# A change to a kernel

A Trainium2 kernel in Tile. Each change is traced through the code before it is run; then its result is given, and at the end why.

## The reference

~~~python
import math
import jax, jax.numpy as jnp
from jax import lax
import numpy as np
D_MODEL = 1024
BATCH = 1
SEQ = 1024
DEPTH = 1
D_SSM = D_MODEL
SSM_GROUP = 16
N_GROUPS = D_SSM // SSM_GROUP
STATE = 64
N_DIR = 2
DT_MIN = 1e-3
DT_MAX = 1e-1
D_CONV = D_MODEL
CONV_W = 3
EPS = 1e-6
SPLIT_SIZES = (D_SSM, D_SSM, D_CONV, D_CONV, D_CONV, D_CONV, D_MODEL, D_MODEL)
D_IN_PROJ = sum(SPLIT_SIZES)
kernel_name = "hybrid_s5_shortconv_gated_block"
def rmsnorm(x, g):
    xf = x.astype(jnp.float32)
    xf = xf * lax.rsqrt(jnp.mean(xf * xf, axis=-1, keepdims=True) + EPS)
    return (xf * g.astype(jnp.float32)).astype(x.dtype)
def cmul(ar, ai, br, bi):
    return ar * br - ai * bi, ar * bi + ai * br
def s5_scan(u, lam_re, lam_im, log_dt, b_re, b_im, c_re, c_im, reverse):
    lam_re = lam_re.astype(jnp.float32)
    lam_im = lam_im.astype(jnp.float32)
    dt = jnp.exp(log_dt.astype(jnp.float32))[:, None]
    mag = jnp.exp(lam_re * dt)
    ab_re, ab_im = mag * jnp.cos(lam_im * dt), mag * jnp.sin(lam_im * dt)
    den = lam_re * lam_re + lam_im * lam_im
    nr, ni = ab_re - 1.0, ab_im
    coef_re = (nr * lam_re + ni * lam_im) / den
    coef_im = (ni * lam_re - nr * lam_im) / den
    bb_re, bb_im = cmul(coef_re[..., None], coef_im[..., None],
                        b_re.astype(jnp.float32), b_im.astype(jnp.float32))
    bu_re = jnp.einsum('blgh,gph->blgp', u, bb_re)
    bu_im = jnp.einsum('blgh,gph->blgp', u, bb_im)
    a_re = jnp.broadcast_to(ab_re, bu_re.shape)
    a_im = jnp.broadcast_to(ab_im, bu_re.shape)
    def combine(e1, e2):
        a1r, a1i, b1r, b1i = e1
        a2r, a2i, b2r, b2i = e2
        ar, ai = cmul(a2r, a2i, a1r, a1i)
        tr, ti = cmul(a2r, a2i, b1r, b1i)
        return ar, ai, tr + b2r, ti + b2i
    _, _, s_re, s_im = lax.associative_scan(combine, (a_re, a_im, bu_re, bu_im),
                                            axis=1, reverse=reverse)
    return (jnp.einsum('blgp,ghp->blgh', s_re, c_re.astype(jnp.float32))
            - jnp.einsum('blgp,ghp->blgh', s_im, c_im.astype(jnp.float32)))
def setup_inputs(seed: int = 0) -> dict:
    key = jax.random.key(seed)
    ks = jax.random.split(key, 20)
    f32 = jnp.float32
    x = jax.random.normal(ks[0], (BATCH, SEQ, D_MODEL), f32)
    norm_g = 1.0 + 0.02 * jax.random.normal(ks[1], (DEPTH, D_MODEL), f32)
    w_in = jax.random.normal(ks[2], (DEPTH, D_MODEL, D_IN_PROJ), f32) * D_MODEL ** -0.5
    n = jnp.arange(STATE, dtype=f32)
    lam_re = -0.5 + 0.01 * jax.random.normal(ks[3], (DEPTH, N_DIR, N_GROUPS, STATE), f32)
    lam_im = math.pi * n + 0.01 * jax.random.normal(ks[4], (DEPTH, N_DIR, N_GROUPS, STATE), f32)
    log_dt = jax.random.uniform(ks[5], (DEPTH, N_DIR, N_GROUPS), f32,
                                minval=math.log(DT_MIN), maxval=math.log(DT_MAX))
    b_scale = (2.0 * SSM_GROUP) ** -0.5
    c_scale = (2.0 * STATE) ** -0.5
    ssm_b_re = jax.random.normal(ks[6], (DEPTH, N_DIR, N_GROUPS, STATE, SSM_GROUP), f32) * b_scale
    ssm_b_im = jax.random.normal(ks[7], (DEPTH, N_DIR, N_GROUPS, STATE, SSM_GROUP), f32) * b_scale
    ssm_c_re = jax.random.normal(ks[8], (DEPTH, N_DIR, N_GROUPS, SSM_GROUP, STATE), f32) * c_scale
    ssm_c_im = jax.random.normal(ks[9], (DEPTH, N_DIR, N_GROUPS, SSM_GROUP, STATE), f32) * c_scale
    ssm_d = jax.random.normal(ks[10], (DEPTH, D_SSM), f32)
    w_glu = jax.random.normal(ks[11], (DEPTH, D_SSM, D_SSM), f32) * D_SSM ** -0.5
    conv_w = jax.random.normal(ks[12], (DEPTH, CONV_W, D_CONV), f32) * CONV_W ** -0.5
    conv_b = 0.01 * jax.random.normal(ks[13], (DEPTH, D_CONV), f32)
    w_branch_a = jax.random.normal(ks[14], (DEPTH, D_SSM, D_MODEL), f32) * D_SSM ** -0.5
    w_branch_b = jax.random.normal(ks[15], (DEPTH, D_CONV, D_MODEL), f32) * D_CONV ** -0.5
    w_out = jax.random.normal(ks[16], (DEPTH, D_MODEL, D_MODEL), f32) * D_MODEL ** -0.5
    final_g = 1.0 + 0.02 * jax.random.normal(ks[17], (D_MODEL,), f32)
    return {"x": x, "norm_g": norm_g, "w_in": w_in, "lam_re": lam_re, "lam_im": lam_im,
            "log_dt": log_dt, "ssm_b_re": ssm_b_re, "ssm_b_im": ssm_b_im,
            "ssm_c_re": ssm_c_re, "ssm_c_im": ssm_c_im, "ssm_d": ssm_d, "w_glu": w_glu,
            "conv_w": conv_w, "conv_b": conv_b, "w_branch_a": w_branch_a,
            "w_branch_b": w_branch_b, "w_out": w_out, "final_g": final_g}
def reference(x, norm_g, w_in, lam_re, lam_im, log_dt, ssm_b_re, ssm_b_im, ssm_c_re,
              ssm_c_im, ssm_d, w_glu, conv_w, conv_b, w_branch_a, w_branch_b, w_out,
              final_g):
    B, L, _ = x.shape
    split_idx = [int(i) for i in np.cumsum(np.array(SPLIT_SIZES))[:-1]]
    h = x
    for layer in range(DEPTH):
        xn = rmsnorm(h, norm_g[layer])
        proj = jnp.einsum('bld,de->ble', xn, w_in[layer])
        u, z_a, v, b_g, c_g, z_b, g_a, g_b = jnp.split(proj, split_idx, axis=-1)
        uf = u.astype(jnp.float32).reshape(B, L, N_GROUPS, SSM_GROUP)
        y = ssm_d[layer].astype(jnp.float32).reshape(N_GROUPS, SSM_GROUP) * uf
        for d in range(N_DIR):
            y = y + s5_scan(uf, lam_re[layer, d], lam_im[layer, d], log_dt[layer, d],
                            ssm_b_re[layer, d], ssm_b_im[layer, d],
                            ssm_c_re[layer, d], ssm_c_im[layer, d], reverse=(d == 1))
        y = jax.nn.gelu(y.reshape(B, L, D_SSM).astype(x.dtype))
        y = y * jax.nn.sigmoid(jnp.einsum('ble,ef->blf', y, w_glu[layer]))
        y_a = y * jax.nn.silu(z_a)
        cv = c_g * v
        pad = (CONV_W - 1) // 2
        cvp = jnp.pad(cv, ((0, 0), (pad, CONV_W - 1 - pad), (0, 0)))
        conv = conv_b[layer]
        for k in range(CONV_W):
            conv = conv + cvp[:, k:k + L] * conv_w[layer, k]
        y_b = b_g * conv * jax.nn.silu(z_b)
        o_a = jnp.einsum('ble,ed->bld', y_a, w_branch_a[layer])
        o_b = jnp.einsum('ble,ed->bld', y_b, w_branch_b[layer])
        merged = jax.nn.sigmoid(g_a) * o_a + jax.nn.sigmoid(g_b) * o_b
        h = h + jnp.einsum('bld,de->ble', merged, w_out[layer])
    return rmsnorm(h, final_g)
_drawn_inputs = setup_inputs
def setup_inputs(seed=0):
    import zlib
    import numpy as np
    out = dict(_drawn_inputs(seed))
    spreads = {}
    factors = {'norm_g': 4.155,
     'lam_re': 64.0,
     'lam_im': 47.576,
     'log_dt': 48.744,
     'ssm_b_re': 64.0,
     'ssm_b_im': 64.0,
     'ssm_c_re': 64.0,
     'ssm_c_im': 64.0,
     'conv_b': 64.0,
     'final_g': 23.699,
     'w_glu': 9.451}
    for name, (base, spread) in spreads.items():
        noise = np.random.default_rng([zlib.crc32(name.encode()), seed]).standard_normal(out[name].shape)
        drawn = base * np.exp(spread * noise) if base else spread * noise
        out[name] = __import__('jax').numpy.asarray(drawn.astype(out[name].dtype))
    for name, factor in factors.items():
        out[name] = (out[name] * factor).astype(out[name].dtype)
    return out
~~~

## The kernel

This version passes the check below. Parts that the changes do not touch are left out, as marked.

~~~python
import math
from contextlib import ExitStack
import concourse.bass as bass
import concourse.tile as tile
from concourse import mybir
from concourse.masks import make_identity
from concourse._compat import with_exitstack
F32 = mybir.dt.float32
F32R = mybir.dt.float32r
I32 = mybir.dt.int32
BF16 = mybir.dt.bfloat16
AF = mybir.ActivationFunctionType
ALU = mybir.AluOpType
PSUM = bass.MemoryType.PSUM
DRAM = bass.MemoryType.DRAM
EPS = 1e-6
NB = 4
MANUAL = {mybir.EngineType.DVE, mybir.EngineType.PE}
LOG2E = 1.4426950408889634
LN2_HI = 0.693359375
LN2_LO = -2.1219444005469057e-4
MAGIC = 12582912.0
def _pieces(x, n, bits=8):
    out = []
    for i in range(n):
        if i == n - 1:
            out.append(x)
            break
        e = math.frexp(x)[1]
        q = 2.0 ** (e - bits)
        p = math.trunc(x / q) * q
        out.append(p)
        x -= p
    return out
PIO2 = _pieces(math.pi / 2, 4) + [0.0]
PIO2[4] = 0.0
def bcast(ap, axis, n):
    shape = list(ap.shape)
    shape.insert(axis, n)
    return ap.unsqueeze(axis).to_broadcast(shape)
@with_exitstack
def block_kernel(
# ... lines 43 to 46 left out
):
    nc = tc.nc
    V, S, G = nc.vector, nc.scalar, nc.gpsimd
    P = 128
    D = 1024
    K = D // P
    T = 8
    NG = 64
    H = 16
    NQ = 4
    GQ = NG // NQ
    L = 8
    NL = P // L
    x_t = x[0].rearrange("(c t) d -> t c d", t=T)
    out_t = out[0].rearrange("(c t) d -> t c d", t=T)
    const = ctx.enter_context(tc.tile_pool(name="const", bufs=1))
    xnp = ctx.enter_context(tc.tile_pool(name="xnp", bufs=1))
    wp = ctx.enter_context(tc.tile_pool(name="wp", bufs=2))
    tp = ctx.enter_context(tc.tile_pool(name="tp", bufs=5))
    dram = ctx.enter_context(tc.tile_pool(name="dram", bufs=1, space=DRAM))
    mmp = ctx.enter_context(tc.tile_pool(name="mmp", bufs=4 - NB // 2, space=PSUM))
    bgp = ctx.enter_context(tc.tile_pool(name="bgp", bufs=NB, space=PSUM))
    def t4(name):
        return tp.tile([P, D], F32, tag="t4", name=name)
    def bank(name):
        return bgp.tile([P, 512], F32, tag="bg", name=name)
    def mm_tile(name):
        return mmp.tile([P, D], F32, tag="mm", name=name)
    def dtile(name, shape):
        return dram.tile(shape, F32, tag=name, name=name)
    ud = [dtile(f"ud{i}", [P, D]) for i in range(K)]
    yd = [dtile(f"yd{i}", [P, D]) for i in range(K)]
    ybd = [dtile(f"ybd{i}", [P, D]) for i in range(K)]
    bd = dtile("bd", [H, NG * 2 * P])
    pw = dtile("pw", [T, NG * 2 * P])
    zsd = [dtile(f"zsd{i}", [P, D]) for i in range(K)]
    zbd = [dtile(f"zbd{i}", [P, D]) for i in range(K)]
    ctd = dtile("ctd", [P, NG // 4 * 192])
    acd = dtile("acd", [P, NQ * L * 4 * GQ])
    gbd = [dtile(f"gbd{i}", [P, D]) for i in range(K)]
    gad = [dtile(f"gad{i}", [P, D]) for i in range(K)]
    ygd = [dtile(f"ygd{i}", [P, D]) for i in range(K)]
    ident = const.tile([P, P], F32, tag="ident", name="ident")
    make_identity(nc, ident)
    mhalf = const.tile([P, 1], F32, tag="mhalf", name="mhalf")
    G.memset(mhalf, -0.5)
    def load_w(w, name):
        raw = wp.tile([P, K, P], F32, tag="wraw", name=f"wr_{name}")
        nc.sync.dma_start(out=raw, in_=w.rearrange("(k p) e -> p k e", p=P))
        hi = wp.tile([P, K, P], F32R, tag="whi", name=f"wh_{name}")
        lo = wp.tile([P, K, P], F32R, tag="wlo", name=f"wl_{name}")
        S.copy(out=hi, in_=raw)
        V.tensor_tensor(out=lo, in0=raw, in1=hi.bitcast(F32), op=ALU.subtract)
        return hi, lo
    def product(w, rhi, rlo, name, by_half=False, w_pair=None, ks=tuple(range(K))):
        whi, wlo = w_pair or load_w(w, name)
        ps = mm_tile(f"ps_{name}")
        matmuls(ps, (whi, wlo), rhi, rlo, ks, by_half, ks[0], ks[-1])
        return ps
    def matmuls(ps, w, rhi, rlo, ks, by_half=False, first=0, last=K - 1):
        pairs = ((w[0], rhi), (w[0], rlo), (w[1], rhi))
        seq = [(k, i, h) for k in ks for i in range(3) for h in range(2)]
        if by_half:
            seq.sort(key=lambda s: s[2])
        for k, i, h in seq:
            l, r = pairs[i]
            nc.tensor.matmul(
                out=ps[:, 512 * h:512 * h + 512],
                lhsT=l[:, k, :],
                rhs=r[k][h] if isinstance(r[k], tuple) else r[k][:, 512 * h:512 * h + 512],
                start=(k == first and i == 0),
                stop=(k == last and i == 2),
            )
    def rstd(ss, pool, name, tagp):
        ms = pool.tile([P, 1], F32, tag=f"{tagp}ms", name=f"ms_{name}")
        V.tensor_scalar(out=ms, in0=ss, scalar1=1.0 / D, scalar2=EPS, op0=ALU.mult, op1=ALU.add)
        r0 = pool.tile([P, 1], F32, tag=f"{tagp}r0", name=f"r0_{name}")
        G.tensor_tensor(out=r0, in0=ms, in1=mhalf, op=ALU.pow)
        q = pool.tile([P, 1], F32, tag=f"{tagp}q", name=f"q_{name}")
        V.tensor_scalar(out=q, in0=r0, scalar1=r0, scalar2=ms, op0=ALU.mult, op1=ALU.mult)
        r1 = pool.tile([P, 1], F32, tag=f"{tagp}r", name=f"r_{name}")
        V.tensor_scalar(out=r1, in0=q, scalar1=-0.5, scalar2=1.5, op0=ALU.mult, op1=ALU.add)
        return r0, r1
    tabs = ctx.enter_context(ExitStack())
    tabp = tabs.enter_context(tc.tile_pool(name="tabp", bufs=1))
    Bt = tabp.tile([P, 2, NG + 1, H], F32, tag="Bt", name="Bt")
    Dk = tabp.tile([P, H], F32, tag="Dk", name="Dk")
    mask = tabp.tile([P, H], F32, tag="mask", name="mask")
    xnh = [xnp.tile([P, D], F32R, tag=f"A0_{k}", name=f"xnh{k}") for k in range(K)]
    xnl = [xnp.tile([P, D], F32R, tag=f"A1_{k}", name=f"xnl{k}") for k in range(K)]
    with ExitStack() as st:
        xp = st.enter_context(tc.tile_pool(name="xp", bufs=3))
        pp = st.enter_context(tc.tile_pool(name="pp", bufs=1))
        rows = pp.tile([40, P], F32, tag="rows", name="rows")
        xts = []
        for t in range(T):
            xt = t4(f"x{t}") if t < 5 else xp.tile([P, D], F32, tag="x", name=f"x{t}")
            xts.append(xt)
        ucol = lambda i: w_in[0][:, P * i:P * i + P]
        nc.sync.dma_start(out=xts[0], in_=x_t[0])
        nc.sync.dma_start(out=xts[1], in_=x_t[1])
# ... lines 148 to 156 left out
        cols = const.tile([P, 40], F32, tag="cols", name="cols")
        cps = bank("cps")
        nc.tensor.transpose(cps[:, 0:40], rows, ident[0:40, 0:40])
        S.copy(out=cols, in_=cps[:, 0:40])
        def normalise(t):
            junk = xp.tile([P, D], BF16, tag="junk", name=f"junk{t}", bufs=2)
            ss = xp.tile([P, 1], F32, tag="ss", name=f"ss{t}")
            S.activation(out=junk, in_=xts[t], func=AF.Square, accum_out=ss)
            r0, r1 = rstd(ss, xp, f"x{t}", "x")
            V.tensor_scalar(out=xts[t], in0=xts[t], scalar1=r0, scalar2=r1, op0=ALU.mult, op1=ALU.mult)
        def turn(ps, t, k):
            o = (t % 4) * P
            nc.tensor.transpose(ps[:, o:o + P], xts[t][:, P * k:P * k + P], ident)
        def keep(ps, h, k):
            hs = slice(512 * h, 512 * h + 512)
            S.activation(out=xnh[k][:, hs], in_=ps, func=AF.Copy, scale=cols[:, k:k + 1])
            V.scalar_tensor_tensor(out=xnl[k][:, hs], in0=ps, scalar=cols[:, k:k + 1],
                                   in1=xnh[k][:, hs].bitcast(F32), op0=ALU.mult, op1=ALU.subtract)
        pst = [bank(f"xt0_{k}") for k in range(NB)]
# ... lines 176 to 182 left out
        for k in range(6):
            keep(pst[k], 0, k)
        for k in (6, 7):
            b_ = bank(f"xt0_{k}")
            for t in range(4):
                turn(b_, t, k)
            keep(b_, 0, k)
        for t in range(4, T):
            normalise(t)
        for kg in range(0, K, NB):
# ... lines 193 to 196 left out
            for k in pst:
                keep(pst[k], 1, k)
        def project_u(i):
            ps = product(ucol(i), xnh, xnl, f"u{i}", by_half=(i < 2), w_pair=w_ahead.get(i))
            us = t4(f"us{i}")
            S.copy(out=us, in_=ps)
            nc.sync.dma_start(out=ud[i], in_=us)
        project_u(0)
        project_u(1)
        def small(name, dt=F32, n=P):
            return pp.tile([NG, n], dt, tag=name, name=name)
# ... lines 208 to 213 left out
        for ri, (b, c) in enumerate(((ssm_b_re, ssm_c_re), (ssm_b_im, ssm_c_im))):
            bt = pp.tile([NG, 2, NG, H], F32, tag=f"braw{ri}", name=f"braw{ri}")
            nc.sync.dma_start(out=bt.rearrange("g d p h -> g d (p h)"), in_=b[0].rearrange("d g p h -> g d (p h)"))
            braw.append(bt)
            ct = pp.tile([P, K, 2, NG], F32, tag=f"craw{ri}", name=f"craw{ri}")
            for d in range(2):
                nc.sync.dma_start(
                    out=ct[:, :, d, :],
                    in_=c[0, d].rearrange("(a g) h p -> (g h) a p", a=K))
            craw.append(ct)
        dpad = pp.tile([H, 4, 32], F32, tag="dpad", name="dpad")
        G.memset(dpad, 0.0)
        nc.sync.dma_start(out=dpad[:, :, 0:H], in_=ssm_d[0].rearrange("(q j h) -> q j h", j=4, h=H))
        def ts2(o, i, s1, s2, op0, op1):
            V.tensor_scalar(out=o, in0=i, scalar1=s1, scalar2=s2, op0=op0, op1=op1)
        def tt(o, a, b, op):
            V.tensor_tensor(out=o, in0=a, in1=b, op=op)
        def stt(o, a, s, b, op0, op1):
            V.scalar_tensor_tensor(out=o, in0=a, scalar=s, in1=b, op0=op0, op1=op1)
        def exp_of(xin, n, tg):
            xc, kk, r, pl = (small(f"{tg}{q}", n=n) for q in ("xc", "kk", "r", "pl"))
            e2 = small(f"{tg}e2", dt=I32, n=n)
            ts2(xc, xin, -200.0, 200.0, ALU.max, ALU.min)
            ts2(kk, xc, LOG2E, MAGIC, ALU.mult, ALU.add)
            ts2(kk, kk, MAGIC, -127.0, ALU.subtract, ALU.max)
            ts2(kk, kk, 128.0, 0.0, ALU.min, ALU.add)
            stt(r, kk, -LN2_HI, xc, ALU.mult, ALU.add)
            stt(r, kk, -LN2_LO, r, ALU.mult, ALU.add)
# ... lines 242 to 247 left out
            tt(pl, pl, e2.bitcast(F32), ALU.mult)
            return pl
        dt = exp_of(ldt, 2, "xd")
        dtb = dt.unsqueeze(2).to_broadcast([NG, 2, NG])
        v3 = lambda a: a.rearrange("g (d p) -> g d p", d=2)
        are, ang = small("are"), small("ang")
        tt(v3(are), v3(lr), dtb, ALU.mult)
# ... lines 255 to 305 left out
        V.reciprocal(out=den, in_=den)
# ... lines 307 to 318 left out
        Q = pp.tile([P, T + 1, 2, NG], F32, tag="Q", name="Q")
        cf = pp.tile([P, 2, NG], F32, tag="cf", name="cf")
        G.memset(Q[:, 0, 0, :], 1.0)
        G.memset(Q[:, 0, 1, :], 0.0)
        S.copy(out=Q[:, 1], in_=aps[:, 0:2 * NG].rearrange("p (r g) -> p r g", r=2))
        S.copy(out=cf, in_=aps[:, 2 * NG:4 * NG].rearrange("p (r g) -> p r g", r=2))
        qt1 = pp.tile([P, 4, NG], F32, tag="qt1", name="qt1")
        qt2 = pp.tile([P, 4, NG], F32, tag="qt2", name="qt2")
# ... lines 327 to 336 left out
        CE = pp.tile([P, NG // 4, 192], F32, tag="CE", name="CE")
        Ein = pp.tile([P, T, 2, NG], F32, tag="Ein", name="Ein")
        S.copy(out=Ein[0:NG], in_=Q[0:NG, T - 1::-1])
        S.copy(out=Ein[NG:P], in_=Q[NG:P, 0:T])
# ... lines 341 to 346 left out
        bt1 = pp.tile([P, 8, NG], F32, tag="bt1", name="bt1")
        bt2 = pp.tile([P, 8, NG], F32, tag="bt2", name="bt2")
# ... lines 349 to 364 left out
        R = pp.tile([P, L, 2, NG], F32, tag="R", name="R")
        S.copy(out=R[:, 0], in_=Q[:, T])
# ... lines 367 to 410 left out
        for ri in range(2):
            for ab in range(2):
# ... lines 413 to 417 left out
                dst = CE[:, 8 * ab:8 * ab + 8, 64 * ri:64 * ri + 64]
                S.activation(out=dst, in_=c_.rearrange("p (b m) -> p b m", b=8), func=AF.Copy,
                             scale=-1.0 if ri else 1.0)
        nc.sync.dma_start(out=ctd, in_=CE.rearrange("p b m -> p (b m)"))
        dps = bank("dps")
        nc.tensor.transpose(dps[:, 0:H], dpad.rearrange("q j h -> q (j h)"), ident[0:H, 0:H])
        S.copy(out=Dk, in_=dps[:, 0:H])
# ... lines 425 to 430 left out
    parts = []
    def vec(us):
        est["dve"] = max(est["dve"], est["pe"]) + us
    def part(ready, us, fn):
        p_ = {"ready": ready, "us": us, "fn": fn, "end": None}
        parts.append(p_)
        return p_
    def put_parts(all_=False):
        while parts and (all_ or parts[0]["ready"] <= est["pe"]):
            p_ = parts.pop(0)
            p_["fn"]()
            est["pe"] += p_["us"]
            p_["end"] = est["pe"]
    def ssm(sp):
        def ready(p_, us):
            return flush[0] or p_["end"] is not None and p_["end"] + us <= est["pe"] + 1.0
        def load_u(blk, name):
            U = sp.tile([P, 4, P], F32, tag="U", name=f"U_{name}", bufs=3)
            base = ud[blk // 2][:, :]
            nc.sync.dma_start(out=U, in_=bass.AP(tensor=base.tensor, offset=base.offset + 4 * (blk % 2) * H * D,
                                                 ap=[[P, P], [H * D, 4], [1, P]]))
            return U
        SBs, lasts = {}, {}
        at = {"n": 0, "t": 20.0}
        def input_block():
            n = at["n"]
            q = n // 4
            if n % 4 == 0:
                SBs[q] = sp.tile([P, P, 2, GQ], F32, tag="SB", name=f"SB{q}", bufs=2)
            SB = SBs[q]
            nm = f"x{n}"
            U = load_u(n, nm)
            rep = []
            for src, outer, tag in ((bd, [[NG * 2 * P, H], [0, T]], "bdt"), (pw, [[0, H], [NG * 2 * P, T]], "pwt")):
                r_ = sp.tile([P, 4, 2, P], F32, tag=tag, name=f"{tag}_{nm}", bufs=2)
                base = src[:, :]
                nc.sync.dma_start(
                    out=r_, in_=bass.AP(tensor=base.tensor, offset=base.offset + 4 * n * 2 * P,
                                        ap=outer + [[1, 4 * 2 * P]]))
                rep.append(r_)
            g_ = sp.tile([P, 4, 2, P], F32, tag="dv", name=f"g_{nm}", bufs=1)
            Wi, pw_ = rep
# ... lines 473 to 476 left out
            V.tensor_tensor(out=Wi[:, :, 1], in0=g_[:, :, 1], in1=pw_[:, :, 1], op=ALU.add)
            vec(3.8)
            gl = 4 * (n % 4)
            def into():
                for ri in range(2):
                    xps = bank(f"xps{ri}_{nm}")
                    x3 = xps.rearrange("p (j c) -> p j c", j=4)
                    for j in range(4):
                        nc.tensor.matmul(out=xps[:, P * j:P * j + P], lhsT=Wi[:, j, ri, :],
                                         rhs=U[:, j, :], start=True, stop=True)
                    dst = SB[:, :, ri, gl:gl + 4].rearrange("p k g -> p g k")
                    S.copy(out=dst[0:NG], in_=x3[0:NG])
                    S.copy(out=dst[NG:P, :, ::-1], in_=x3[NG:P])
# ... lines 490 to 492 left out
        def lags(b):
# ... lines 494 to 496 left out
            V.tensor_tensor(out=ks[:, 7], in0=kf[:, 0:H], in1=ks[:, 7], op=ALU.add)
            vec(0.45)
            toe = sp.tile([P, 4, P], F32, tag="toe", name=f"toe_{b['nm']}")
            for j in range(4):
# ... lines 501 to 505 left out
            def out_():
# ... lines 507 to 512 left out
                ys = sp.tile([P, 4, P], F32, tag="ys", name=f"ys_{b['nm']}")
# ... lines 514 to 519 left out
        def output_block(n, SB):
            gl = 4 * (n % 4)
            nm = f"y{n}"
            U = load_u(n, nm)
            ce = sp.tile([P, 192], F32, tag="ce", name=f"ce_{nm}")
# ... lines 525 to 527 left out
            W = sp.tile([P, 4, 2, T + 2, H], F32, tag="W", name=f"W_{nm}")
# ... lines 529 to 531 left out
            Sx = sp.tile([P, 4, 2, P], F32, tag="Sx", name=f"Sx_{nm}")
# ... lines 533 to 539 left out
            for ri in range(2):
                gt = sp.tile([P, 4, T, H], F32, tag="dv", name=f"gt{ri}_{nm}", bufs=1)
                V.tensor_tensor(out=Wm[:, :, ri], in0=bcast(ct[:, ri], 2, T), in1=er, op=ALU.mult)
                V.tensor_tensor(out=gt, in0=bcast(ct[:, 1 - ri], 2, T), in1=ei, op=ALU.mult)
                V.tensor_tensor(out=Wm[:, :, ri], in0=Wm[:, :, ri], in1=gt,
                                op=ALU.subtract if ri else ALU.add)
            vec(4.1)
            b = dict(nm=nm, n=n, U=U, Sx=Sx, W=W, out=None,
                     Wl=Wm.rearrange("p j r t h -> p j r (t h)"))
            def middle():
# ... lines 550 to 560 left out
                ks = b["ks"] = sp.tile([P, 15, H], F32, tag="ks", name=f"ks_{nm}")
                S.copy(out=ks[:, 0:8].rearrange("p q h -> p (q h)"), in_=kb[:, 0:P])
                S.copy(out=ks[:, 8:15].rearrange("p q h -> p (q h)"), in_=kf[:, H:P])
            b["part"] = part(est["dve"] + 0.5, 1.1, middle)
            return b
        scanned, put_out = set(), set()
        def inputs():
            for n in range(NG // 4):
                while not (flush[0] or at["t"] <= est["pe"] + 1.0) or n >= 8 and n // 4 - 2 not in put_out:
                    yield False
                input_block()
                yield True
        def scans():
            for q in range(NQ):
                while at["n"] < 4 * (q + 1) or not ready(lasts[q], 5.0):
                    yield False
                SB = SBs[q]
                ac = sp.tile([P, L, 2, 2 * GQ], F32, tag="ac", name=f"ac_{q}", bufs=1)
                nc.sync.dma_start(out=ac, in_=acd[:, 4 * L * GQ * q:4 * L * GQ * (q + 1)])
                def step(z, o, i, n, us):
                    t_ = sp.tile([P, NL, 2, 2, GQ], F32, tag="dv", name=f"st_{q}", bufs=1)
                    V.tensor_tensor(out=t_[:, 0:n].rearrange("p b r s g -> p b r (s g)"),
                                    in0=bcast(z.rearrange("p b r g -> p b (r g)"), 2, 2),
                                    in1=bcast(ac[:, i], 1, n), op=ALU.mult)
                    for s_ in range(2):
                        V.tensor_tensor(out=o, in0=o, in1=t_[:, 0:n, :, s_], op=ALU.add)
                    vec(us)
                Z = SB.rearrange("p (b i) r g -> p b i r g", i=L)
                todo = [(Z[:, :, i - 1], Z[:, :, i], 0, NL, 2.72) for i in range(1, L)]
# ... lines 590 to 595 left out
        def outputs():
            bs = []
            for n in range(NG // 4):
                while n // 4 not in scanned:
# ... lines 600 to 603 left out
                    else:
                        yield False
                while len(bs) > 1 and not (bs[-2]["out"] and bs[-2]["out"]["end"] is not None):
                    yield False
                bs.append(output_block(n, SBs[n // 4]))
                if n % 4 == 3:
                    put_out.add(n // 4)
# ... lines 611 to 622 left out
                if got is None:
                    alive.remove(w)
                elif got:
                    yield True
                    break
            else:
                if alive:
                    yield False
    def col(w, i):
        return cols[:, 8 * w + i:8 * w + i + 1]
    def wcol(unit, i):
        return w_in[0][:, D * unit + P * i:D * unit + P * i + P]
    def keep_u(i):
        def done(ps):
            us = t4(f"us{i}")
            S.copy(out=us, in_=ps)
            nc.sync.dma_start(out=ud[i], in_=us)
        return done
    def silu(to, i):
        def done(ps):
            sg = t4(f"sz{i}")
            vec(1.25)
            S.activation(out=sg, in_=ps, func=AF.Sigmoid)
            V.tensor_tensor(out=sg, in0=ps, in1=sg, op=ALU.mult)
            nc.sync.dma_start(out=to[i], in_=sg)
        return done
    def sigm(to, i):
        def done(ps):
            sg = t4(f"sg{i}")
            S.activation(out=sg, in_=ps, func=AF.Sigmoid)
            nc.sync.dma_start(out=to[i], in_=sg)
        return done
    NGA = 4
    items = [(wcol(0, i), keep_u(i)) for i in range(K // 2, K)]
    for i in range(K):
        items += [(wcol(7, i), sigm(gbd, i)), (wcol(1, i), silu(zsd, i))]
    for i in range(K):
        items.append((wcol(5, i), silu(zbd, i)))
        if i < NGA:
            items.append((wcol(6, i), sigm(gad, i)))
    def projections():
        pair, done = load_w(items[0][0], "p0"), None
        for n, (w, next_done) in enumerate(items):
            ps = mm_tile(f"ps_p{n}")
            for k in range(K):
                matmuls(ps, pair, xnh, xnl, [k])
                est["pe"] += 6 * 0.2266
                if k == 0 and done:
                    done(ps_before)
                if k == 1 and n + 1 < len(items):
                    nxt = load_w(items[n + 1][0], f"p{n + 1}")
                    vec(1.18)
                if n + 1 == len(items) and k:
                    if k == 1:
                        late["first"] = load_pair(0)
                    elif 2 <= k <= 6:
                        while "S" not in late:
                            flush[0] = True
                            push()
                        prep(0, late["first"], k)
                yield
            pair, done, ps_before = nxt, next_done, ps
        done(ps_before)
    def slot(pool, tag, k, dt, name):
        return pool.tile([P, D], dt, tag=f"{tag}_{k}", name=f"{name}{k}")
    def split(src, hi, lo):
        S.copy(out=hi, in_=src)
        V.tensor_tensor(out=lo, in0=src, in1=hi.bitcast(F32), op=ALU.subtract)
    ybh, ybl = [], []
    late = {}
    HK = K // 2
    half = (slice(0, 512), slice(512, D))
    def beside():
        with ExitStack() as own:
            sp = own.enter_context(tc.tile_pool(name="sp", bufs=2))
# ... lines 698 to 703 left out
        sx = gs.enter_context(tc.tile_pool(name="sx", bufs=1))
        late["sw"] = gs.enter_context(tc.tile_pool(name="sw", bufs=1))
        late["S"] = {n: [] for n in "1234"}
        for k in range(HK):
            xs = []
            for kk in (k, k + HK):
                x_ = t4(f"xf{kk}")
                V.tensor_tensor(out=x_, in0=xnh[kk].bitcast(F32), in1=xnl[kk].bitcast(F32), op=ALU.add)
                vec(1.18)
                xs.append(x_)
            yield True
            for names, ops in (("31", ((xs[0], 0, xs[0], 1, ALU.subtract), (xs[0], 1, xs[1], 1, ALU.add))),
                               ("24", ((None, 1, xs[0], 0, ALU.subtract), (xs[1], 0, None, 0, ALU.subtract)))):
                f_ = t4(f"s{names}_{k}")
                for h, (l, lh, r, rh, op) in enumerate(ops):
                    V.tensor_tensor(out=f_[:, half[h]], in0=(before if l is None else l)[:, half[lh]],
                                    in1=(f_ if r is None else r)[:, half[rh]], op=op)
                h_ = sx.tile([P, D], F32R, tag=f"h{names}_{k}", name=f"sh{names}_{k}")
                l_ = sx.tile([P, D], F32R, tag=f"l{names}_{k}", name=f"sl{names}_{k}")
                split(f_, h_, l_)
                vec(2.6)
                for h, n in enumerate(names):
                    late["S"][n].append((h_[:, half[h]], l_[:, half[h]]))
                before = f_
                yield True
    pairs7 = [(u, i) for i in range(0, K, 2) for u in (2, 4, 3)] + [(6, i) for i in range(NGA, K, 2)]
    def load_pair(p):
        u, i = pairs7[p]
        w = {}
        for n, q in (("a", i), ("b", i + 1)):
            w[n] = wp.tile([P, K, P], F32, tag="wraw", name=f"wr_{n}{p}")
            nc.sync.dma_start(out=w[n], in_=wcol(u, q).rearrange("(k p) e -> p k e", p=P))
        return w
    def two(p, w, name, src, bufs=1):
        h_ = late["sw"].tile([P, HK, P], F32R, tag=f"h{name}", name=f"h{name}_{p}", bufs=bufs)
        l_ = late["sw"].tile([P, HK, P], F32R, tag=f"l{name}", name=f"l{name}_{p}", bufs=bufs)
        split(src, h_, l_)
        vec(0.66)
        w[name] = (h_, l_)
    def diff(p, w, name, x_, y_):
        f_ = w["fT2"] if name == "T4" else late["sw"].tile([P, HK, P], F32, tag="tf", name=f"f{name}_{p}", bufs=2)
        V.tensor_tensor(out=f_, in0=x_, in1=y_, op=ALU.subtract)
        vec(0.66)
        w["f" + name] = f_
    def prep(p, w, stage):
        a, b = w["a"], w["b"]
        if stage == 2:
            diff(p, w, "T1", b[:, 0:HK], a[:, 0:HK])
            diff(p, w, "T2", b[:, HK:K], w["fT1"])
        elif stage == 3:
            hi = wp.tile([P, K, P], F32R, tag="whi", name=f"ha_{p}")
            lo = wp.tile([P, K, P], F32R, tag="wlo", name=f"la_{p}")
            split(a, hi, lo)
            vec(1.18)
            w["B11"], w["B21"] = (hi[:, 0:HK], lo[:, 0:HK]), (hi[:, HK:K], lo[:, HK:K])
            two(p, w, "T2", w["fT2"])
        elif stage == 4:
            two(p, w, "T1", w["fT1"])
            diff(p, w, "T3", b[:, HK:K], b[:, 0:HK])
        elif stage == 5:
            two(p, w, "T3", w["fT3"])
            diff(p, w, "T4", a[:, HK:K], w["fT2"])
        elif stage == 6:
            two(p, w, "B22", b[:, HK:K])
        elif stage == 0:
            two(p, w, "T4", w["fT4"])
    def seven(p, w):
        sx = late["S"]
        u, i = pairs7[p]
        A = lambda o, h: [(xnh[o + k][:, half[h]], xnl[o + k][:, half[h]]) for k in range(HK)]
        o_ = [held(q, f"v{i + q}") if u == 2 else t4(f"go{p}_{q}") for q in range(2)]
        at = lambda q, h: o_[q][:, half[h]]
        wide = {}
        def prod(n, xs, place=None):
            if place is None:
                ps = bank(f"g{n}_{p}")
            else:
                if place[0] not in wide:
                    wide[place[0]] = mm_tile(f"gw{place[0]}_{p}")
                ps = wide[place[0]][:, half[place[1]]]
            for k in range(HK):
                for i_, (l, r) in enumerate(((0, 0), (0, 1), (1, 0))):
                    nc.tensor.matmul(out=ps, lhsT=w[n][l][:, k, :], rhs=xs[k][r],
                                     start=k == 0 and i_ == 0, stop=k == HK - 1 and i_ == 2)
            est["pe"] += 12 * 0.2266
            return ps
        def plus(q, h, ps, in_, end=False):
            V.tensor_tensor(out=at(q, h), in0=ps, in1=in_, op=ALU.add)
            vec(0.66)
            if end and u >= 6:
                S.activation(out=at(q, h), in_=at(q, h), func=AF.Sigmoid)
        g = prod("B11", A(0, 0))
        yield 0
        S.copy(out=at(0, 0), in_=g)
        g = prod("T2", sx["2"])
        yield 1
        plus(0, 1, g, at(0, 0))
        g = prod("T1", sx["1"], (0, 0))
        yield 2
        plus(1, 0, g, at(0, 1))
        g = prod("T3", sx["3"], (0, 1))
        yield 3
        plus(1, 1, g, at(1, 0), True)
        plus(0, 1, g, at(0, 1))
        g = prod("B21", A(HK, 0))
        yield 4
        plus(0, 0, g, at(0, 0), True)
        g = prod("B22", sx["4"])
        yield 5
        plus(1, 0, g, at(1, 0), True)
        g = prod("T4", A(HK, 1), (1, 0))
        yield 6
        plus(0, 1, g, at(0, 1), True)
        if u >= 6:
            for q in range(2):
                nc.sync.dma_start(out=(gbd if u == 7 else gad)[i + q], in_=o_[q])
        elif u == 2:
            vs[:] = o_
        elif u == 4:
            later_c(i, o_, vs)
        elif u == 3:
            later_b(i, o_)
    jobs, accs, vs = [], {}, []
    def held(q, name):
        return late["sw"].tile([P, D], F32, tag=f"held{q}", name=name)
    def later_c(i, cv, v):
        z = {}
        def by_v(q):
            vec(1.18)
            V.tensor_tensor(out=cv[q], in0=cv[q], in1=v[q], op=ALU.mult)
            z[q] = held(q, f"z{i + q}")
            nc.sync.dma_start(out=z[q], in_=zbd[i + q])
        def begin(q):
            accs[q] = t4(f"acc{i + q}")
            S.activation(out=accs[q], in_=cv[q], func=AF.Identity, scale=col(2, i + q), bias=col(4, i + q))
        def taps(q, w):
            for do, so, n in ((P, 0, 7 * P), (1, 7 * P, P - 1)) if w == 1 else ((0, P, 7 * P), (7 * P, 1, P - 1)):
                V.scalar_tensor_tensor(out=accs[q][:, do:do + n], in0=cv[q][:, so:so + n], scalar=col(w, i + q),
                                       in1=accs[q][:, do:do + n], op0=ALU.mult, op1=ALU.add)
        def gate(q):
            V.tensor_tensor(out=accs[q], in0=accs[q], in1=z[q], op=ALU.mult)
        def first():
            by_v(0)
            begin(0)
        def third():
            gate(0)
            begin(1)
        jobs.extend([first, lambda: by_v(1), lambda: taps(0, 1), lambda: taps(0, 3), third,
                     lambda: taps(1, 1), lambda: taps(1, 3), lambda: gate(1)])
    def later_b(i, yb):
        def end(q):
            V.tensor_tensor(out=yb[q], in0=yb[q], in1=accs[q], op=ALU.mult)
            nc.sync.dma_start(out=ybd[i + q], in_=yb[q])
        jobs.extend([lambda: end(0), lambda: end(1)])
    def yb_ahead(k):
        yt = t4(f"ybt{k}")
        nc.sync.dma_start(out=yt, in_=ybd[k])
        hi = tuple(xnh[2 * k + h][:, half[1]] for h in range(2))
        lo = tuple(xnl[2 * k + h][:, half[1]] for h in range(2))
        for h in range(2):
            split(yt[:, half[h]], hi[h], lo[h])
        ybh.append(hi)
        ybl.append(lo)
    def gates():
        w = late["first"]
        for p in range(len(pairs7)):
            for n in seven(p, w):
                if n == 0:
                    prep(p, w, 0)
                    nxt = load_pair(p + 1) if p + 1 < len(pairs7) else None
                if nxt and n:
                    prep(p + 1, nxt, n)
                for _ in range(min(2, len(jobs))):
                    jobs.pop(0)()
                if p == len(pairs7) - 1 and n in (3, 5):
                    yb_ahead((n - 3) // 2)
                yield
            w = nxt
    with ExitStack() as st:
        st.enter_context(tc.manual_schedule(engines=MANUAL))
        flush = [False]
        side = beside()
        def push():
            while True:
                put_parts(flush[0])
                if not flush[0] and est["dve"] > est["pe"] + 1.0:
                    return
                got = next(side, None)
                if got is None:
                    return put_parts(flush[0])
                if not got and not flush[0]:
                    return
        for _ in projections():
            push()
        flush[0] = True
        push()
        for _ in gates():
            pass
    late["st"].close()
    p2 = ctx.enter_context(tc.tile_pool(name="p2", bufs=1))
    for k in range(2, K):
        yt = t4(f"ybt{k}")
        nc.sync.dma_start(out=yt, in_=ybd[k])
        h_, l_ = slot(p2, "B0", k, F32R, "ybh"), slot(p2, "B1", k, F32R, "ybl")
        split(yt, h_, l_)
        ybh.append(h_)
        ybl.append(l_)
    m1 = []
    for i in range(K):
        ps = product(w_branch_b[0][:, P * i:P * i + P], ybh, ybl, f"ob{i}")
        s_ = slot(p2, "C", i, F32, "m1")
        nc.sync.dma_start(out=s_, in_=gbd[i])
        V.tensor_tensor(out=s_, in0=ps, in1=s_, op=ALU.mult)
        m1.append(s_)
    ygh, ygl = [None] * K, [None] * K
    ks = [4, 5, 6, 7, 0, 1, 2, 3]
    for k in ks:
        yt = t4(f"yt{k}")
        yb_ = yd[k][:, :]
        for t in range(T):
            nc.sync.dma_start(out=yt[:, P * t:P * t + P],
                              in_=bass.AP(tensor=yb_.tensor, offset=yb_.offset + t * H * D,
                                          ap=[[P, 8], [D, H], [1, P]]))
        q = t4(f"yq{k}")
        S.activation(out=q, in_=yt, func=AF.Square)
        V.tensor_scalar(out=q, in0=q, scalar1=0.044715, scalar2=1.0, op0=ALU.mult, op1=ALU.add)
        V.tensor_tensor(out=q, in0=q, in1=yt, op=ALU.mult)
        S.activation(out=q, in_=q, func=AF.Sigmoid, scale=2.0 * math.sqrt(2.0 / math.pi))
        V.tensor_tensor(out=yt, in0=yt, in1=q, op=ALU.mult)
        nc.sync.dma_start(out=ygd[k], in_=yt)
        ygh[k], ygl[k] = slot(xnp, "A0", k, F32R, "ygh"), slot(xnp, "A1", k, F32R, "ygl")
        split(yt, ygh[k], ygl[k])
    yg = []
    for i in range(K):
        ps = product(w_glu[0][:, P * i:P * i + P], ygh, ygl, f"glu{i}", ks=ks)
        zt = t4(f"zt{i}")
        nc.sync.dma_start(out=zt, in_=zsd[i])
        y_ = slot(p2, "B1", i, F32, "yg")
        nc.sync.dma_start(out=y_, in_=ygd[i])
        sg = t4(f"sgl{i}")
        S.activation(out=sg, in_=ps, func=AF.Sigmoid)
        V.tensor_tensor(out=zt, in0=zt, in1=y_, op=ALU.mult)
        V.tensor_tensor(out=y_, in0=zt, in1=sg, op=ALU.mult)
        yg.append(y_)
    yah, yal = [], []
    for k in range(K):
        h_, l_ = slot(xnp, "A0", k, F32R, "yah"), slot(xnp, "A1", k, F32R, "yal")
        split(yg[k], h_, l_)
        yah.append(h_)
        yal.append(l_)
    mh, ml = [], []
    for i in range(K):
        ps = product(w_branch_a[0][:, P * i:P * i + P], yah, yal, f"oa{i}")
        t_ = t4(f"mg{i}")
        nc.sync.dma_start(out=t_, in_=gad[i])
        V.tensor_tensor(out=t_, in0=ps, in1=t_, op=ALU.mult)
        V.tensor_tensor(out=t_, in0=t_, in1=m1[i], op=ALU.add)
        h_, l_ = slot(p2, "C", i, F32R, "mh"), slot(p2, "B0", i, F32R, "ml")
        split(t_, h_, l_)
        mh.append(h_)
        ml.append(l_)
    wo = []
    for h in range(2):
        for k in range(0, K, 2):
            raw = wp.tile([P, 2, 512], F32, tag="wraw", name=f"wor{h}_{k}")
# ... lines 969 to 971 left out
            for j in range(2):
                w_ = slot(p2 if h == 0 else xnp, "B1" if h == 0 else "A0", k + j, F32R, f"wo{h}_")
                split(raw[:, j, :], w_[:, 0:512], w_[:, 512:1024])
                wo.append(w_)
    fg = wp.tile([P, D], F32, tag="whi", name="fg")
    nc.sync.dma_start(out=fg, in_=final_g.partition_broadcast(P))
    res, sss = [], []
    for t in range(T):
        r_ = slot(xnp, "A1", t, F32, "res")
        nc.sync.dma_start(out=r_, in_=x_t[t])
        res.append(r_)
        ss = const.tile([P, 4], F32, tag=f"oss{t}", name=f"oss{t}")
        sss.append(ss)
    for h in range(2):
        for t in range(T):
# ... lines 987 to 989 left out
            for c, (o, n) in enumerate(cuts):
# ... lines 991 to 998 left out
                V.tensor_tensor(out=res[t][:, hs], in0=ps[:, 0:n], in1=res[t][:, hs], op=ALU.add)
                junk = t4(f"oj{h}_{t}_{c}")
                S.activation(out=junk[:, 0:n], in_=res[t][:, hs], func=AF.Square,
                             accum_out=sss[t][:, h + c:h + c + 1])
                V.tensor_tensor(out=res[t][:, hs], in0=res[t][:, hs], in1=fg[:, hs], op=ALU.mult)
            if h == 1:
                st_ = const.tile([P, 1], F32, tag="ost", name=f"ost{t}", bufs=2)
# ... lines 1006 to 1008 left out
                r0, r1 = rstd(st_, const, f"o{t}", "o")
                o_ = t4(f"out{t}")
                if last:
                    V.tensor_tensor(out=r0, in0=r0, in1=r1, op=ALU.mult)
                    S.activation(out=o_[:, 0:384], in_=res[t][:, 0:384], func=AF.Copy, scale=r0)
                    nc.scalar.dma_start(out=out_t[t][:, 0:384], in_=o_[:, 0:384])
                    V.tensor_scalar(out=o_[:, 384:], in0=res[t][:, 384:], scalar1=r0, scalar2=None, op0=ALU.mult)
# ... lines 1016 to 1019 left out
_INS = ['x', 'norm_g', 'w_in', 'lam_re', 'lam_im', 'log_dt', 'ssm_b_re', 'ssm_b_im', 'ssm_c_re',
        'ssm_c_im', 'ssm_d', 'w_glu', 'conv_w', 'conv_b', 'w_branch_a', 'w_branch_b', 'w_out', 'final_g']
_OUTS = [((1, 1024, 1024), 'float32')]
def kernel(**inputs):
# ... lines 1024 to 1030 left out
    for name in _INS:
        a = _np.ascontiguousarray(inputs[name])
        arrays[f"in_{name}_dram"] = a
        args.append(nc.dram_tensor(f"in_{name}_dram", a.shape, _mybir.dt.from_np(a.dtype), kind="ExternalInput").ap())
    for i, (shape, dtype) in enumerate(_OUTS):
        dt = _mybir.dt.from_np(_np.dtype(dtype))
        args.append(nc.dram_tensor(f"out_{i}_dram", shape, dt, kind="ExternalOutput").ap())
    with _tile.TileContext(nc) as tc:
        block_kernel(tc, *args)
    r = _run(nc, [arrays], core_ids=[0])
    got = tuple(r.results[0][f"out_{i}_dram"] for i in range(len(_OUTS)))
    return got[0]
~~~

## The check

Each version is built for the chip and then run in the instruction-level simulator with its race detector on. The run must end, and the outputs must be finite and agree with the reference within bounds. A version can fail by a data race, a semaphore race, a deadlock, NaN or inf, wrong values, a read of memory that it has not written, or a refusal by the build. The simulator fills memory that was never written with NaN and refuses most reads of bytes that still belong to an earlier tile. Tile gives a tile its slot at its first write; tiles of one tag take their slots in the order in which the code first writes them, while other ready work may be reordered; a deadlock over slots is found when the kernel is built.

## Change 1, to the kernel above

~~~diff
--- before.py
+++ after.py
@@ -652,7 +652,7 @@
             S.activation(out=sg, in_=ps, func=AF.Sigmoid)
             nc.sync.dma_start(out=to[i], in_=sg)
         return done
-    NGA = 4
+    NGA = 8
     items = [(wcol(0, i), keep_u(i)) for i in range(K // 2, K)]
     for i in range(K):
         items += [(wcol(7, i), sigm(gbd, i)), (wcol(1, i), silu(zsd, i))]
@@ -826,35 +826,40 @@
     jobs, accs, vs = [], {}, []
     def held(q, name):
         return late["sw"].tile([P, D], F32, tag=f"held{q}", name=name)
+    def z(q, h):
+        return xnl[2 * q + h][:, half[1]].bitcast(F32)
     def later_c(i, cv, v):
-        z = {}
         def by_v(q):
             vec(1.18)
             V.tensor_tensor(out=cv[q], in0=cv[q], in1=v[q], op=ALU.mult)
-            z[q] = held(q, f"z{i + q}")
-            nc.sync.dma_start(out=z[q], in_=zbd[i + q])
         def begin(q):
             accs[q] = t4(f"acc{i + q}")
             S.activation(out=accs[q], in_=cv[q], func=AF.Identity, scale=col(2, i + q), bias=col(4, i + q))
         def taps(q, w):
+            vec(1.4)
             for do, so, n in ((P, 0, 7 * P), (1, 7 * P, P - 1)) if w == 1 else ((0, P, 7 * P), (7 * P, 1, P - 1)):
                 V.scalar_tensor_tensor(out=accs[q][:, do:do + n], in0=cv[q][:, so:so + n], scalar=col(w, i + q),
                                        in1=accs[q][:, do:do + n], op0=ALU.mult, op1=ALU.add)
-        def gate(q):
-            V.tensor_tensor(out=accs[q], in0=accs[q], in1=z[q], op=ALU.mult)
         def first():
             by_v(0)
             begin(0)
-        def third():
-            gate(0)
+        def fourth():
+            taps(0, 3)
             begin(1)
-        jobs.extend([first, lambda: by_v(1), lambda: taps(0, 1), lambda: taps(0, 3), third,
-                     lambda: taps(1, 1), lambda: taps(1, 3), lambda: gate(1)])
+        jobs.extend([first, lambda: by_v(1), lambda: taps(0, 1), fourth, lambda: taps(1, 1), lambda: taps(1, 3)])
+        for q in range(2):
+            for h in range(2):
+                nc.sync.dma_start(out=z(q, h), in_=zbd[i + q][:, half[h]])
     def later_b(i, yb):
+        def gate(q):
+            vec(1.18)
+            V.tensor_tensor(out=yb[q], in0=yb[q], in1=accs[q], op=ALU.mult)
         def end(q):
-            V.tensor_tensor(out=yb[q], in0=yb[q], in1=accs[q], op=ALU.mult)
+            vec(1.3)
+            for h in range(2):
+                V.tensor_tensor(out=yb[q][:, half[h]], in0=yb[q][:, half[h]], in1=z(q, h), op=ALU.mult)
             nc.sync.dma_start(out=ybd[i + q], in_=yb[q])
-        jobs.extend([lambda: end(0), lambda: end(1)])
+        jobs.extend([lambda: gate(0), lambda: end(0), lambda: gate(1), lambda: end(1)])
     def yb_ahead(k):
         yt = t4(f"ybt{k}")
         nc.sync.dma_start(out=yt, in_=ybd[k])
@@ -873,7 +878,7 @@
                     nxt = load_pair(p + 1) if p + 1 < len(pairs7) else None
                 if nxt and n:
                     prep(p + 1, nxt, n)
-                for _ in range(min(2, len(jobs))):
+                if jobs:
                     jobs.pop(0)()
                 if p == len(pairs7) - 1 and n in (3, 5):
                     yb_ahead((n - 3) // 2)
~~~

### Trace

1. The hunks in order.
- `NGA = 8`: `items` gains `(wcol(6, i), sigm(gad, i))` for i = 4..7. `pairs7` depends on `range(NGA, K, 2)`.
- `z(q, h)`: the `zbd` rows now land in `xnl[2q+h][:, half[1]]`, viewed as F32, in place of tag `held{q}`.
- `later_c`: eight jobs become six, the gate by z leaves, and the four z loads are issued at once on sync.
- `later_b`: two jobs become four: `gate(0)`, `end(0)`, `gate(1)`, `end(1)`; tiles `yb`, `accs`, DRAM `ybd`.
- `gates`: at most one job is popped per yield, where it was two.

2. `items`: 4 u columns, 16 for units 7 and 1, 8 for unit 5 and now 8 for unit 6, so 36 instead of 32. `sigm(gad, i)` writes `gad[4..7]`, which `seven` wrote before under `u >= 6`. The late reader `nc.sync.dma_start(out=t_, in_=gad[i])` therefore has a writer for all eight i. Closed by `items.append((wcol(6, i), sigm(gad, i)))`.

3. `pairs7` now: `[(u, i) for i in range(0, K, 2) for u in (2, 4, 3)]` gives (2,0),(4,0),(3,0), ... ,(2,6),(4,6),(3,6), which is 12 entries. `range(8, 8, 2)` is empty, so the former tail (6,4),(6,6) is gone. The last pair is p = 11 = (3, 6). `load_pair(0)` and the stages of `prep` still address p = 0 and p + 1 up to 11.

4. Does z overwrite an operand still needed? z covers `xnl[0..3]`, columns 512..1023. `seven` uses `A(0, 0)` (tiles 0..3, half 0), `A(HK, 0)` and `A(HK, 1)` (tiles 4..7). No product reads tiles 0..3, half 1. The earlier readers, the projections and the `x_` sums in `beside`, come before `gates`, and Tile records write-after-read on tiles. The DMA moves F32 to an F32 view of SBUF, 512 columns each side. Closed by the list `A` builds.

5. Does each group's z survive until its use? For i = 0, the z loads are traced at the end of p = 1; `end(0)`, `end(1)` are popped in p = 3 (n = 1 and n = 3); the next loads come at the end of p = 4. This holds for i = 0, 2, 4.

6. Job count, first trip. After p = 1, six jobs are queued. During p = 2, the seven yields n = 0..6 pop all six at n = 0..5. At the end of p = 2, `later_b` adds four; p = 3 pops them at n = 0..3. By the end of p = 4 the queue is empty again. `accs[q]` is replaced only in p = 5, after `gate` has read it. The `v` tiles under `held{q}` are read by `by_v` at n = 0 and 1 of p = 2, before p = 3 writes the next. Middle trip, i = 4: p = 7 queues six, p = 8 runs them and queues four, p = 9 runs those. `ybd[4]` and `ybd[5]` are written.

7. Slots of tag `t4` (5 buffers), middle trip p = 8. Live: cv0, cv1 from p = 7, then go0, acc0 and go1: five. acc1 is the sixth; `fourth` runs `taps(0, 3)`, the last use of cv0, before `begin(1)`, so acc1 takes cv0's slot. During p = 9, acc0, acc1, go0, go1 are consumed by n = 3, and p = 9 itself writes `held` tiles. p = 10 finds free slots. No cycle here.

8. Last trip, i = 6. p = 10 = (4,6) queues six jobs at its end. p = 11 = (3,6) pops them at n = 0..5, and n = 6 finds the queue empty. After its last yield, `seven` continues: `plus(0, 1, g, at(0, 1), True)`, then `elif u == 3: later_b(i, o_)`, which appends `gate(0)`, `end(0)`, `gate(1)`, `end(1)` for i = 6. Then the generator ends.

9. Who pops these four? In `gates`, `jobs.pop(0)()` stands inside `for n in seven(p, w):`, whose body does not run again once the generator is exhausted. `w = nxt` follows, and the outer loop has no p = 12. The caller is `for _ in gates(): pass`, followed by `late["st"].close()` and the `p2` pool. No other printed line touches `jobs` after that. In the version before, the pairs (6,4),(6,6) came after (3,6) and drained the queue; the first hunk removed them.

10. Consequence: `nc.sync.dma_start(out=ybd[i + q], in_=yb[q])` is never emitted for i + q = 6 and 7. Is there another writer of those DRAM tiles? `ybd` is declared by `dtile`, written in `end` and read in `yb_ahead` and in `for k in range(2, K)`. The lines printed give `ybd` no second writer. The trips k = 6 and k = 7 of `nc.sync.dma_start(out=yt, in_=ybd[k])` read two [128, 1024] DRAM tiles that nothing has written.

11. How far would the bytes go? `split` makes `ybh[6]`, `ybh[7]`, and `product(w_branch_b..., ybh, ybl, ...)` contracts over all k in 0..7, so each `m1[i]`, and then the whole output, would take in the unwritten data, filled with NaN by the simulator.

12. A second question: can the build stop earlier over slots at p = 11? `yb_ahead(0)` at n = 3 needs a `t4` slot, with cv1, go0, go1, acc0, acc1 held, and DVE order is manual. If acc0 stayed live, its split would wait for cv1, whose `taps(1, 3)` follows at n = 5. But `gate(0)` for acc0 is never emitted here, so acc0's last use is `taps(0, 3)` at n = 3, and its slot frees before `ybt0`. `yb_ahead(1)` at n = 5 comes after `taps(1, 3)`, when cv1 and acc1 are free. No cycle.

13. A third: `yb_ahead(0)` and `yb_ahead(1)` write `xnl[0..3][:, half[1]]`, the bytes of z(0,·), z(1,·) for i = 6. Those z values have no emitted reader, so the overwrite adds no separate visible fault.

14. Ranking: the missing stores to `ybd[6]` and `ybd[7]` follow from loop counts alone and hold on every schedule. The first thing met is the load of never-written DRAM; NaN in the output would be its result. The forecast is a failure by a read of memory never written.

Verdict before the run: it reads memory that it has not written, or goes out of bounds (chance of passing: 3 in 100).

### Result

The version produced NaN or inf.

~~~text
NonfiniteError: ybd6_97 has 131072 nan elements, 100%
~~~

## Trying a fix

Steps 8 to 10 found this fault. The `ybd6_97` of the message is the tile `ybd[6]`: 131072 NaN elements are all of its 128 × 1024. A repair must drain `jobs`, and before that keep `z` and the `t4` slots clear of `yb_ahead`, since steps 12 and 13 leaned on the missing jobs.

~~~diff
--- before.py
+++ after.py
@@ -864,6 +864,6 @@
         yt = t4(f"ybt{k}")
         nc.sync.dma_start(out=yt, in_=ybd[k])
-        hi = tuple(xnh[2 * k + h][:, half[1]] for h in range(2))
-        lo = tuple(xnl[2 * k + h][:, half[1]] for h in range(2))
+        hi = tuple(xnh[2 * k + h][:, half[0]] for h in range(2))
+        lo = tuple(xnl[2 * k + h][:, half[0]] for h in range(2))
         for h in range(2):
             split(yt[:, half[h]], hi[h], lo[h])
@@ -881,8 +881,10 @@
                 if jobs:
                     jobs.pop(0)()
-                if p == len(pairs7) - 1 and n in (3, 5):
-                    yb_ahead((n - 3) // 2)
+                if p == len(pairs7) - 1 and n in (5, 6):
+                    yb_ahead(n - 5)
                 yield
             w = nxt
+        while jobs:
+            jobs.pop(0)()
     with ExitStack() as st:
         st.enter_context(tc.manual_schedule(engines=MANUAL))
~~~

The drain emits the stores of `ybd[6]` and `ybd[7]`. `half[0]` of tiles 0 to 3 has its last reader in `B11` of p = 11, so `z` survives in `half[1]`. With acc0 now live, all five `t4` slots are held at n = 3; at n = 5 `taps(1, 3)` has freed cv1, and `ybt1` can reuse that slot at n = 6. The remaining risk is a slot cycle through the left-out lines or the Scalar engine's order, which looks small. Chance of passing: 88 in 100.

The patched version passed the check.

The run confirms that the drain, with `yb_ahead` moved, passes the check; the patched version was not run on a chip. It cures the fault. Neither hunk was tested alone, so the need for `half[0]` and for n = 5 and 6 rests on the code. It gives up the earlier start of `yb_ahead`, at n = 3 and 5. Another place, not tried, would be to call `yb_ahead` after the drain, with `half[1]` kept.

## Why change 1 failed

A load needs an earlier store: that rule comes from the check's text, and the missing store comes from the code. Before the change the trailing pairs (6, 4) and (6, 6) gave the queue the yields that it needed. On a chip (not run) the branch's tiles 6 and 7 would still be missing and whatever the DRAM held would enter every output: harm.

The trace in hindsight. The forecast named the right fault and tiles, though the run reports it as NaN and not as a read of unwritten memory. Steps 8 to 10 decided it. Step 6 is false where it says "By the end of p = 4 the queue is empty again": the queue is empty from n = 3 of p = 3, but the tail of p = 4, pair (4, 2), queues six jobs through `later_c`. The verdict does not rest on it. Step 10 leaned on left-out lines having no second writer of `ybd`; the run settles that for tile 6. That the message came at all settles step 12's doubt about a build stop over slots in the failing version. Steps 12 and 13 hold only while the four jobs are missing, so a repair that emits them has to look again at the slots and at the bytes of `z`, as the patch does.

To carry over. When a change shortens a work list whose later entries drain a queue of deferred jobs, count the jobs still queued after the last entry's final yield, and check that each deferred store is emitted before the loads that need it. When the jobs are put back, check again the slots and bytes that looked free only because the jobs were missing.
